# A change to a kernel

A Trainium2 kernel in Tile. Each change is traced through the code before it is run; then its result is given, and at the end why.

## The inputs

From the reference program:

~~~python
D_MODEL = 1024
BATCH = 1
SEQ = 256
DEPTH = 2
PLE_DIM = 256
BLOCK = 128
EPS = 1e-6
ROPE_THETA = 10000.0
MLA_HEADS = 8
MLA_Q_LORA = 384
MLA_KV_LORA = 256
MLA_NOPE = 64
MLA_ROPE = 32
MLA_V = 64
MLA_IN = MLA_Q_LORA + MLA_KV_LORA + MLA_ROPE
MLA_OUT = MLA_HEADS * MLA_V
DIFF_HEADS = 4
DIFF_QK = 64
DIFF_V = 2 * DIFF_QK
DIFF_QK_W = DIFF_HEADS * 2 * DIFF_QK
DIFF_IN = 2 * DIFF_QK_W + DIFF_HEADS * DIFF_V
DIFF_OUT = DIFF_HEADS * DIFF_V
SB_HEADS = 8
SB_DIM = 64
SB_W = SB_HEADS * SB_DIM
SB_IN = 3 * SB_W
SB_OUT = SB_W
D_IN = MLA_IN + DIFF_IN + SB_IN
N_BRANCH = 3
D_FF = 2816
kernel_name = "hybrid_mla_diff_stickbreak_macaron_ple"
~~~

The reference program's inputs, by name, type and shape:

~~~text
x: float32 [1, 256, 1024]
p: float32 [2, 1, 256, 256]
g_ffn1: float32 [2, 1024]
w1_a: float32 [2, 1024, 2816]
w3_a: float32 [2, 1024, 2816]
w2_a: float32 [2, 2816, 1024]
g_mix: float32 [2, 1024]
w_in: float32 [2, 1024, 3744]
g_cq: float32 [2, 384]
g_ckv: float32 [2, 256]
w_uq: float32 [2, 384, 768]
w_ukv: float32 [2, 256, 1024]
lambda_q1: float32 [2, 64]
lambda_k1: float32 [2, 64]
lambda_q2: float32 [2, 64]
lambda_k2: float32 [2, 64]
g_subln: float32 [2, 128]
w_o_mla: float32 [2, 512, 1024]
w_o_diff: float32 [2, 512, 1024]
w_o_sb: float32 [2, 512, 1024]
w_branch_gate: float32 [2, 1024, 3072]
w_out: float32 [2, 1024, 1024]
g_ffn2: float32 [2, 1024]
w1_b: float32 [2, 1024, 2816]
w3_b: float32 [2, 1024, 2816]
w2_b: float32 [2, 2816, 1024]
g_ple: float32 [2, 1024]
w_ple_gate: float32 [2, 1024, 1024]
w_ple_proj: float32 [2, 256, 1024]
g_final: float32 [1024]
~~~

## The kernel

This version passes the check below.

~~~python
import math
from contextlib import ExitStack
import concourse.bass as bass
import concourse.tile as tile
from concourse import mybir
from concourse._compat import with_exitstack
F32 = mybir.dt.float32
F32R = mybir.dt.float32r
AF = mybir.ActivationFunctionType
ALU = mybir.AluOpType
PSUM = bass.MemoryType.PSUM
P = 128
L = 2
S = 256
TB = S // P
D = 1024
KT = D // P
FF = 2816
FC = 256
NFC = FF // FC
EPS = 1e-6
NEG = -1.0e30
MLA_H, DIFF_H, SB_H = 8, 4, 8
ROPE_T = 10000.0
U = 1024
@with_exitstack
def trunk(ctx: ExitStack, tc: tile.TileContext, a: dict, out: bass.AP):
    nc = tc.nc
    V, A, G, PE = nc.vector, nc.scalar, nc.gpsimd, nc.tensor
    cp = ctx.enter_context(tc.tile_pool(name="cp", bufs=1))
    wp = ctx.enter_context(tc.tile_pool(name="wp", bufs=1))
    sp = ctx.enter_context(tc.tile_pool(name="sp", bufs=6))
    ps = ctx.enter_context(tc.tile_pool(name="ps", bufs=2, space=PSUM))
    n_tile = [0]
    def nm(s):
        n_tile[0] += 1
        return f"{s}_{n_tile[0]}"
    def const(name, shape):
        t = cp.tile(shape, F32, tag=name, name=name)
        tc.keep_in_program_order(nc.sync.dma_start(t, a[name]))
        return t
    xhi = cp.tile([P, TB, KT, P], F32R, tag="xhi", name="xhi")
    xlo = cp.tile([P, TB, KT, P], F32R, tag="xlo", name="xlo")
    h = [cp.tile([P, D], F32, tag=f"h{tb}", name=f"h{tb}") for tb in range(TB)]
    A.preload_act_table_set("silu_and_others")
    gcol = const("gcol", [P, L, 4, KT])
    late = [
        ("gmla", [P, L, 5]), ("gsub", [P, L]), ("ropec", [P, TB, 32]), ("ropes", [P, TB, 32]),
        ("lamv", [P, L, 4, 64]), ("maskm", [P, 384]), ("biasd", [P, DIFF_H, 384]), ("masks", [P, 384]), ("tri", [P, P]),
    ]
    ones = cp.tile([P, P], F32, tag="ones", name="ones")
    G.memset(ones, 1.0)
    nones = cp.tile([P, P], F32R, tag="nones", name="nones")
    A.mul(nones, ones, -1.0)
    mhalf = cp.tile([P, 1], F32, tag="mhalf", name="mhalf")
    G.memset(mhalf, -0.5)
    def load(src, n=U, pool=None, step=U):
        raw = wp.tile([P, U], F32, tag="raw", name=nm("raw"), bufs=4)
        if pool is None:
            hi = wp.tile([P, U], F32R, tag="whi", name=nm("whi"), bufs=7)
            lo = wp.tile([P, U], F32R, tag="wlo", name=nm("wlo"), bufs=7)
        else:
            hi = pool.tile([P, U], F32R, tag="whi", name=nm("whi"), bufs=4)
            lo = pool.tile([P, U], F32R, tag="wlo", name=nm("wlo"), bufs=4)
        for i in range(0, n, step):
            c = slice(i, min(i + step, n))
            nc.sync.dma_start(raw[:, c], src[:, c])
            A.copy(hi[:, c], raw[:, c])
            V.tensor_tensor(out=lo[:, c], in0=raw[:, c], in1=hi[:, c].bitcast(F32), op=ALU.subtract)
        return hi, lo
    def mm3(o, lhs, rhs, first, last):
        PE.matmul(o, lhs[0], rhs[0], start=first, stop=False)
        PE.matmul(o, lhs[0], rhs[1], start=False, stop=False)
        PE.matmul(o, lhs[1], rhs[0], start=False, stop=last)
    def bank(tag, bufs):
        return ps.tile([P, 512], F32, tag=tag, name=nm(tag), bufs=bufs)
    def bank_mm():
        return bank("mm", 2)
    def bank_tr():
        return bank("tr", 2)
    def bank_acc():
        return bank("acc", 4)
    def x_at(tb, kt):
        return xhi[:, tb, kt, :], xlo[:, tb, kt, :]
    def small(name, w=1):
        return sp.tile([P, w], F32, tag=f"sm{w}", name=nm(name), bufs=12)
    def scratch():
        return sp.tile([P, 512], F32, tag="xg", name=nm("xg"), bufs=2)
    def rsqrt_mean(ss, d):
        m = small("ms")
        G.tensor_scalar(out=m, in0=ss, scalar1=1.0 / d, scalar2=EPS, op0=ALU.mult, op1=ALU.add)
        r = sp.tile([P, 1], F32, tag="rr", name=nm("r"), bufs=24)
        G.tensor_tensor(out=r, in0=m, in1=mhalf, op=ALU.pow)
        return r
    def split_T(t, hi, lo):
        A.copy(hi, t)
        V.tensor_tensor(out=lo, in0=t, in1=hi.bitcast(F32), op=ALU.subtract)
    def split_g(src, hi, lo, g):
        A.activation(hi, src, AF.Copy, scale=g)
        V.scalar_tensor_tensor(
            out=lo, in0=src, scalar=g, in1=hi.bitcast(F32), op0=ALU.mult, op1=ALU.subtract,
        )
    def norm_T(tb, g):
        for n in range(2):
            t = bank_tr()
            for j in range(4):
                k = 4 * n + j
                PE.transpose(t[:, j * P : (j + 1) * P], h[tb][:, k * P : (k + 1) * P], ident)
            xg = scratch()
            x4 = xg.rearrange("p (j t) -> p j t", j=4)
            gb = g[:, 4 * n : 4 * n + 4, None].to_broadcast([P, 4, P])
            V.tensor_tensor(out=x4, in0=t.rearrange("p (j t) -> p j t", j=4), in1=gb, op=ALU.mult)
            split_T(x4, xhi[:, tb, 4 * n : 4 * n + 4, :], xlo[:, tb, 4 * n : 4 * n + 4, :])
    def norm_r(tb, cuts=(0, 512, D)):
        n = len(cuts) - 1
        ss = small("ss", n)
        for i in range(n):
            junk = sp.tile([P, 512], F32, tag="junk", name=nm("junk"), bufs=1)
            w = cuts[i + 1] - cuts[i]
            A.activation(junk[:, :w], h[tb][:, cuts[i] : cuts[i + 1]], AF.Square, accum_out=ss[:, i : i + 1])
        part = ss[:, 0:1]
        for i in range(1, n - 1):
            t = small("ss1")
            G.tensor_tensor(out=t, in0=part, in1=ss[:, i : i + 1], op=ALU.add)
            part = t
        t = small("ss1")
        G.tensor_scalar(out=t, in0=part, scalar1=1.0 / D, scalar2=EPS, op0=ALU.mult, op1=ALU.add)
        m = small("ms")
        G.tensor_scalar(out=m, in0=ss[:, n - 1 : n], scalar1=1.0 / D, scalar2=t, op0=ALU.mult, op1=ALU.add)
        rr = sp.tile([P, 1], F32, tag="rr", name=nm("r"), bufs=24)
        G.tensor_tensor(out=rr, in0=m, in1=mhalf, op=ALU.pow)
        return rr
    pend = []
    def settle():
        while pend:
            pend.pop()()
    def ffn(li, w13, w2, r, g, first=False, aside=None):
        with tc.tile_pool(name=nm("fp"), bufs=3) as fp:
            if first:
                sq, un0 = start(fp)
            acc = []
            ffT = {}
            def up(c):
                nonlocal r
                un = un0 if first and c == 0 else [load(w13[li, c, i]) for i in range(4)]
                fhi = fp.tile([P, 2, S], F32R, tag="fhi", name=nm("fhi"), bufs=4)
                flo = fp.tile([P, 2, S], F32R, tag="flo", name=nm("flo"), bufs=4)
                ffT[c] = (fhi, flo)
                prs = []
                for tb in range(TB):
                    o = bank_mm()
                    for kt in range(KT):
                        w = [x[:, (kt % 2) * 512 : (kt % 2) * 512 + 512] for x in un[kt // 2]]
                        mm3(o, x_at(tb, kt), w, kt == 0, kt == KT - 1)
                        if kt == 1:
                            settle()
                    if r is None:
                        r = start_r(sq)
                    act = fp.tile([P, FC], F32, tag="act", name=nm("act"))
                    A.activation(act, o[:, :FC], AF.Silu, scale=r[tb])
                    pr = fp.tile([P, FC], F32, tag="pr", name=nm("pr"), bufs=4)
                    V.scalar_tensor_tensor(
                        out=pr, in0=o[:, FC:], scalar=r[tb], in1=act, op0=ALU.mult, op1=ALU.mult
                    )
                    prs.append(pr)
                return prs
            def turn(c, prs):
                fhi, flo = ffT[c]
                t = bank_tr()
                for tb in range(TB):
                    for j in range(2):
                        PE.transpose(t[:, j * S + tb * P : j * S + (tb + 1) * P], prs[tb][:, j * P : (j + 1) * P], ident)
                split_T(t.rearrange("p (j t) -> p j t", j=2), fhi, flo)
            def load2(cs):
                return {c: [load(w2[li, 2 * c + j]) for j in range(2)] for c in cs}
            def down(cs, un, tb, n):
                for c in cs:
                    for j in range(2):
                        kt = 2 * c + j
                        f = [x[:, j, tb * P : (tb + 1) * P] for x in ffT[c]]
                        w = [x[:, n * 512 : (n + 1) * 512] for x in un[c][j]]
                        mm3(acc[2 * tb + n], f, w, kt == 0, kt == 2 * NFC - 1)
            prs = {}
            for c in range(NFC):
                prs[c] = up(c)
                if first and c == 1:
                    soon()
                if first and c == 3:
                    later()
                if c == 5 and aside is not None:
                    aside()
                if c == 1:
                    acc.extend(bank_acc() for _ in range(4))
                if c >= 1:
                    turn(c - 1, prs[c - 1])
                if c >= 2:
                    un = load2([c - 2])
                    for tb in range(TB):
                        for n in range(2):
                            down([c - 2], un, tb, n)
            turn(NFC - 1, prs[NFC - 1])
            cs = [NFC - 2, NFC - 1]
            un = load2(cs)
            ro = []
            for tb in range(TB):
                for n in range(2):
                    down(cs, un, tb, n)
                    hn = h[tb][:, n * 512 : (n + 1) * 512]
                    V.scalar_tensor_tensor(
                        out=hn, in0=acc[2 * tb + n], scalar=0.5, in1=hn, op0=ALU.mult, op1=ALU.add
                    )
                    if tb == 1 and n == 0:
                        norm_T(0, g)
                ro.append(norm_r(tb))
            pend.append(lambda: norm_T(1, g))
            return ro
    def mixer(li, r, g_next):
        with tc.tile_pool(name=nm("xp"), bufs=1) as xp, tc.tile_pool(name=nm("tp"), bufs=2) as tp:
            nr = []
            for tb in range(TB):
                t = sp.tile([P, 1], F32, tag="nr", name=nm("nr"), bufs=4)
                G.tensor_scalar(out=t, in0=r[tb], scalar1=-1.0, scalar2=0.0, op0=ALU.mult, op1=ALU.add)
                nr.append(t)
            HALF = (slice(0, P), slice(P, 3 * P))
            TOK = (slice(0, P), slice(P, 2 * P))
            made = {}
            def make_rbc():
                rbc = xp.tile([P, S], F32, tag="rbc", name=nm("rbc"))
                rbq = xp.tile([P, S], F32, tag="rbq", name=nm("rbq"))
                o = bank_tr()
                for tb in range(TB):
                    dg = scratch()[:, :P]
                    V.tensor_scalar_mul(dg, ident, r[tb])
                    PE.matmul(o[:, TOK[tb]], ones, dg, start=True, stop=True)
                A.copy(rbc, o[:, :S])
                A.mul(rbq, o[:, :S], 0.125)
                made["rbc"], made["rbq"] = rbc, rbq
            def make_lam():
                dots = small("dots", 2)
                j64 = sp.tile([P, 64], F32, tag="j64", name=nm("j64"), bufs=2)
                for i in range(2):
                    V.tensor_tensor(out=j64, in0=lamv[:, li, 2 * i, :], in1=lamv[:, li, 2 * i + 1, :], op=ALU.mult)
                    V.reduce_sum(dots[:, i : i + 1], j64, axis=mybir.AxisListType.X)
                ex = small("ex", 2)
                A.activation(ex, dots, AF.Exp)
                lam = sp.tile([P, 1], F32, tag="lam", name=nm("lam"), bufs=2)
                lam_init = 0.8 - 0.6 * math.exp(-0.3 * li)
                V.scalar_tensor_tensor(
                    out=lam, in0=ex[:, 0:1], scalar=lam_init, in1=ex[:, 1:2], op0=ALU.add, op1=ALU.subtract
                )
                gs = sp.tile([P, 1], F32, tag="gs", name=nm("gs"), bufs=2)
                V.tensor_scalar_mul(gs, gsub[:, li : li + 1], 1.0 - lam_init)
                made["lam"], made["gs"] = lam, gs
            def qk_proj(base, name):
                t = made[name] = xp.tile([P, 8, S], F32, tag="w0" if base else "w2", name=nm(name))
                for i in range(8):
                    w = load(a["wqk"][li, base + i])
                    o = bank_mm()
                    for kt in range(KT):
                        wl = [x[:, kt * P : (kt + 1) * P] for x in w]
                        xr = [xhi[:, :, kt, :], xlo[:, :, kt, :]]
                        mm3(o[:, :S].rearrange("p (b t) -> p b t", b=TB), wl, xr, kt == 0, kt == KT - 1)
                    V.tensor_tensor(out=t[:, i, :], in0=o[:, :S], in1=made["rbq" if i < 4 else "rbc"], op=ALU.mult)
                    yield 1
            def v_proj(i, name):
                v = made[name] = xp.tile([P, TB, 512], F32, tag="vA" if i else "vB", name=nm(name))
                un = [load(a["wv"][li, i, j]) for j in range(4)]
                for tb in range(TB):
                    o = bank_mm()
                    for kt in range(KT):
                        w = [x[:, (kt % 2) * 512 : (kt % 2) * 512 + 512] for x in un[kt // 2]]
                        mm3(o, x_at(tb, kt), w, kt == 0, kt == KT - 1)
                        if kt == 1:
                            settle()
                    A.mul(v[:, tb, :], o, r[tb])
                    yield 2
            def gates(b):
                for n in range(2):
                    gt = made["gate", b, n] = xp.tile([P, TB, 512], F32, tag="gate", name=nm("gate"), bufs=2)
                    un = [load(a["wg"][li, b, n, j]) for j in range(4)]
                    for tb in range(TB):
                        o = bank_mm()
                        for kt in range(KT):
                            w = [x[:, (kt % 2) * 512 : (kt % 2) * 512 + 512] for x in un[kt // 2]]
                            mm3(o, x_at(tb, kt), w, kt == 0, kt == KT - 1)
                        gb = gt[:, tb, :]
                        A.activation(gb, o, AF.Exp, scale=nr[tb])
                        A.activation(gb, gb, AF.Ln, bias=1.0)
                        A.activation(gb, gb, AF.Exp, scale=-1.0)
                        yield 2
            def proj_o(b, y):
                if b == 0:
                    made["merged"] = xp.tile([P, TB, D], F32, tag="w1", name=nm("merged"))
                merged = made["merged"]
                for n in range(2):
                    c = slice(n * 512, (n + 1) * 512)
                    gt = made["gate", b, n]
                    un = [load(a["wo"][li, b, n, j]) for j in range(2)]
                    for tb in range(TB):
                        o = bank_mm()
                        for kt in range(4):
                            w = [x[:, (kt % 2) * 512 : (kt % 2) * 512 + 512] for x in un[kt // 2]]
                            mm3(o, [x[:, kt, TOK[tb]] for x in y], w, kt == 0, kt == 3)
                        mc = merged[:, tb, c]
                        if b == 0:
                            V.tensor_tensor(out=mc, in0=o, in1=gt[:, tb, :], op=ALU.mult)
                        else:
                            t = scratch()
                            V.tensor_tensor(out=t, in0=o, in1=gt[:, tb, :], op=ALU.mult)
                            V.tensor_tensor(out=mc, in0=mc, in1=t, op=ALU.add)
                        yield 1
            def turn_merged(n):
                for tb in range(TB):
                    t = bank_tr()
                    for j in range(4):
                        k = 4 * n + j
                        PE.transpose(
                            t[:, j * P : (j + 1) * P], made["merged"][:, tb, k * P : (k + 1) * P], ident,
                        )
                    split_T(
                        t.rearrange("p (j t) -> p j t", j=4),
                        xhi[:, tb, 4 * n : 4 * n + 4, :], xlo[:, tb, 4 * n : 4 * n + 4, :],
                    )
            def mla_down():
                un = [load(a["wz"][li, i], 672) for i in range(KT)]
                cq2 = tp.tile([P, 2, 384], F32, tag="t2", name=nm("cq"), bufs=1)
                made["mla"] = []
                os = [[bank_acc(), bank_acc()] for _ in range(TB)]
                for kt in range(KT):
                    for tb in range(TB):
                        for i, (b0, b1) in enumerate(((0, 384), (384, 672))):
                            w = [x[:, b0:b1] for x in un[kt]]
                            mm3(os[tb][i][:, : b1 - b0], x_at(tb, kt), w, kt == 0, kt == KT - 1)
                for tb, o in enumerate(os):
                    cq = cq2[:, tb, :]
                    A.mul(cq, o[0][:, :384], r[tb])
                    ck = tp.tile([P, 288], F32, tag="ck", name=nm("ck"))
                    A.mul(ck, o[1][:, :288], r[tb])
                    junk = sp.tile([P, 512], F32, tag="junk", name=nm("junk"), bufs=1)
                    s = small("ssq", 2)
                    A.activation(junk[:, :384], cq, AF.Square, accum_out=s[:, 0:1])
                    A.activation(junk[:, :256], ck[:, :256], AF.Square, accum_out=s[:, 1:2])
                    made["mla"].append((cq, ck, rsqrt_mean(s[:, 0:1], 384), rsqrt_mean(s[:, 1:2], 256)))
            def mla_turn():
                cqT = [xp.tile([P, 4, S], F32R, tag=t, name=nm("cqT")) for t in ("yh1", "yl1")]
                ckT = [xp.tile([P, 2, S], F32R, tag=f"ckT{i}", name=nm("ckT")) for i in range(2)]
                made["cqT"], made["ckT"] = cqT, ckT
                for j in range(5):
                    t = bank_tr()
                    for tb in range(TB):
                        cq, ck = made["mla"][tb][:2]
                        src = cq[:, j * P : (j + 1) * P] if j < 3 else ck[:, (j - 3) * P : (j - 2) * P]
                        PE.transpose(t[:, TOK[tb]], src, ident)
                    hi, lo = [x[:, j % 3, :] for x in (cqT if j < 3 else ckT)]
                    split_g(t[:, :S], hi, lo, gmla[:, li, j : j + 1])
                    if j % 2:
                        yield
            def rope(dst, src, tb, nh):
                c, s = ropec[:, tb, None, :], ropes[:, tb, None, :]
                if nh > 1:
                    c, s = c.to_broadcast([P, nh, 32]), s.to_broadcast([P, nh, 32])
                t = tp.tile([P, MLA_H, 32], F32, tag="rt", name=nm("rt"), bufs=1)[:, :nh, :]
                V.tensor_tensor(out=t[:, :, 0:16], in0=src[:, :, 16:32], in1=s[:, :, 0:16], op=ALU.mult)
                V.tensor_tensor(out=t[:, :, 16:32], in0=src[:, :, 0:16], in1=s[:, :, 16:32], op=ALU.mult)
                V.tensor_tensor(out=dst, in0=src, in1=c, op=ALU.mult)
                V.tensor_tensor(out=dst, in0=dst, in1=t, op=ALU.add)
            def mla_up(tb):
                if tb == 0:
                    made["uq"] = [load(a["wuq"][li, i], 768) for i in range(3)]
                    made["ukv"] = [load(a["wukv"][li, i]) for i in range(2)]
                    for k, t in (("qT", "w0"), ("kT", "w1")):
                        made[k] = xp.tile([P, MLA_H, S], F32, tag=t, name=nm(k))[:96]
                    made["vA"] = xp.tile([P, TB, 512], F32, tag="vA", name=nm("vA"))
                _, ck, rq, rkv = made["mla"][tb]
                qf = tp.tile([P, MLA_H, 96], F32, tag="t0", name=nm("qf"), bufs=1)
                for u in range(2):
                    o = bank_mm()
                    for kt in range(3):
                        w = [x[:, u * 384 : (u + 1) * 384] for x in made["uq"][kt]]
                        mm3(o[:, :384], [x[:, kt, TOK[tb]] for x in made["cqT"]], w, kt == 0, kt == 2)
                    A.mul(qf[:, 4 * u : 4 * u + 4, :], o[:, :384].rearrange("p (h d) -> p h d", h=4), rq)
                rope(qf[:, :, 64:96], qf[:, :, 64:96], tb, MLA_H)
                kf = tp.tile([P, MLA_H, 96], F32, tag="t1", name=nm("kf"), bufs=1)
                kr = tp.tile([P, 1, 32], F32, tag="kr", name=nm("kr"), bufs=1)
                rope(kr, ck[:, 256:288].rearrange("p (o d) -> p o d", o=1), tb, 1)
                V.tensor_copy(kf[:, :, 64:96], kr.to_broadcast([P, MLA_H, 32]))
                for u in range(2):
                    o = bank_mm()
                    for kt in range(2):
                        w = [x[:, u * 512 : (u + 1) * 512] for x in made["ukv"][kt]]
                        mm3(o, [x[:, kt, TOK[tb]] for x in made["ckT"]], w, kt == 0, kt == 1)
                    if u == 0:
                        A.mul(kf[:, :, 0:64], o.rearrange("p (h d) -> p h d", h=MLA_H), rkv)
                    else:
                        A.mul(made["vA"][:, tb, :], o, rkv)
                made["qkf"] = qf, kf
            def mla_heads(tb, part):
                for f, fT in (list(zip(made["qkf"], (made["qT"], made["kT"])))[part],):
                    for u in range(2):
                        t = bank_tr()
                        for j in range(4):
                            PE.transpose(t[:96, j * P : (j + 1) * P], f[:, 4 * u + j, :], ident)
                        src = t[:96, :].rearrange("p (j t) -> p j t", j=4)
                        if u == 0:
                            A.copy(fT[:, 4 * u : 4 * u + 4, TOK[tb]], src)
                        else:
                            V.tensor_copy(fT[:, 4 * u : 4 * u + 4, TOK[tb]], src)
            def scores(q, k):
                o = bank_acc()
                PE.matmul(o[:, 0:P], q[:, 0:P], k[:, 0:P], start=True, stop=True)
                PE.matmul(o[:, P : 3 * P], q[:, P : 2 * P], k, start=True, stop=True)
                return o
            def softmax_exp(o, bias, scale):
                e = tp.tile([P, 384], F32, tag="e", name=nm("e"), bufs=4)
                mx = small("mx", 2)
                for i, c in enumerate(HALF):
                    V.tensor_tensor_reduce(
                        out=e[:, c], in0=o[:, c], in1=bias[:, c], scale=1.0, scalar=-3.0e38,
                        op0=ALU.add, op1=ALU.max, accum_out=mx[:, i : i + 1],
                    )
                nmx = small("nmx", 2)
                V.tensor_scalar_mul(nmx, mx, -scale)
                sm = small("sum", 2)
                for i, c in enumerate(HALF):
                    A.activation(
                        e[:, c], e[:, c], AF.Exp, bias=nmx[:, i : i + 1], scale=scale,
                        accum_out=sm[:, i : i + 1],
                    )
                rs = small("rs", 2)
                V.reciprocal(rs, sm)
                return e, rs
            def transposed(e):
                t = bank_tr()
                for j in range(3):
                    PE.transpose(t[:, j * P : (j + 1) * P], e[:, j * P : (j + 1) * P], ident)
                eT = tp.tile([P, 384], F32, tag="eT", name=nm("eT"), bufs=3)
                A.copy(eT, t[:, :384])
                return eT
            def av_T(o, rows, v, c, eT):
                vv = [v[:, tb, c] for tb in range(TB)]
                PE.matmul(o[rows, 0 : 2 * P], vv[0], eT[:, 0 : 2 * P], start=True, stop=False)
                PE.matmul(o[rows, P : 2 * P], vv[1], eT[:, 2 * P : 3 * P], start=False, stop=True)
            def mla_head(hh, y):
                e, rs = softmax_exp(scores(made["qT"][:, hh, :], made["kT"][:, hh, :]), maskm, 96.0**-0.5)
                for j, c in enumerate(HALF):
                    V.tensor_scalar_mul(e[:, c], e[:, c], rs[:, j : j + 1])
                yield
                eT = transposed(e)
                yield
                if hh % 2 == 0:
                    made["oyA"] = bank_acc()
                oy, i = made["oyA"], 64 * (hh % 2)
                av_T(oy, slice(i, i + 64), made["vA"], slice(64 * hh, 64 * hh + 64), eT)
                if hh % 2:
                    split_T(oy[:, :S], y[0][:, hh // 2, :], y[1][:, hh // 2, :])
            def diff_head(hh, y):
                qk, v = made["dqk"], made["vB"]
                os = [bank_acc(), bank_acc()]
                for part in range(2):
                    for c in range(2):
                        rows = slice(64 * c, 64 * c + 64)
                        q, k = qk[rows, hh, TOK[part]], qk[rows, 4 + hh, : (part + 1) * P]
                        PE.matmul(os[c][:, HALF[part]], q, k, start=True, stop=True)
                (e0, r0), (e1, r1) = [softmax_exp(o, biasd[:, hh, :], 1.0) for o in os]
                r1l = small("r1l", 2)
                V.tensor_scalar_mul(r1l, r1, made["lam"])
                for j, c in enumerate(HALF):
                    V.tensor_scalar_mul(e1[:, c], e1[:, c], r1l[:, j : j + 1])
                    V.scalar_tensor_tensor(
                        out=e0[:, c], in0=e0[:, c], scalar=r0[:, j : j + 1], in1=e1[:, c],
                        op0=ALU.mult, op1=ALU.subtract,
                    )
                yield
                eT = transposed(e0)
                yield
                oy = bank_acc()
                vv = [v[:, tb, hh * P : (hh + 1) * P] for tb in range(TB)]
                PE.matmul(oy[:, 0:P], eT[:, 0:P], vv[0], start=True, stop=True)
                PE.matmul(oy[:, P : 2 * P], eT[:, P : 2 * P], vv[0], start=True, stop=False)
                PE.matmul(oy[:, P : 2 * P], eT[:, 2 * P : 3 * P], vv[1], start=False, stop=True)
                on = scratch()[:, :S].rearrange("p (b t) -> p b t", b=TB)
                for tb in range(TB):
                    junk = sp.tile([P, 512], F32, tag="junk", name=nm("junk"), bufs=1)
                    s = small("sso")
                    A.activation(junk[:, :P], oy[:, TOK[tb]], AF.Square, accum_out=s)
                    V.tensor_scalar_mul(on[:, tb, :], oy[:, TOK[tb]], rsqrt_mean(s, P))
                yield
                t = bank_tr()
                for tb in range(TB):
                    PE.transpose(t[:, TOK[tb]], on[:, tb, :], ident)
                gs = made["gs"]
                A.activation(y[0][:, hh, :], t[:, :S], AF.Copy, scale=gs)
                V.scalar_tensor_tensor(
                    out=y[1][:, hh, :], in0=t[:, :S], scalar=gs, in1=y[0][:, hh, :].bitcast(F32),
                    op0=ALU.mult, op1=ALU.subtract,
                )
            def sb_pair(hp, y):
                W = 384
                qk, v = made["sqk"], made["vC"]
                x = tp.tile([P, 2, W], F32, tag="t0", name=nm("sx"), bufs=1)
                os = [bank_acc(), bank_acc()]
                for part, c in enumerate((slice(0, 2 * P), slice(2 * P, W))):
                    for i in range(2):
                        rows = slice(64 * i, 64 * i + 64)
                        k, q = qk[rows, 4 + hp, TOK[part]], qk[rows, hp, part * P :]
                        PE.matmul(os[i][:, c], k, q, start=True, stop=True)
                for i in range(2):
                    V.tensor_tensor(out=x[:, i, :], in0=os[i][:, :W], in1=masks, op=ALU.add)
                t = tp.tile([P, 2, W], F32, tag="t1", name=nm("st"), bufs=1)
                A.activation(t, x, AF.Abs)
                A.activation(t, t, AF.Exp, scale=-1.0)
                A.activation(t, t, AF.Ln, bias=1.0)
                lb = tp.tile([P, 2, W], F32, tag="t2" if hp % 2 else "t3", name=nm("slb"), bufs=1)
                V.scalar_tensor_tensor(out=lb, in0=x, scalar=0.0, in1=t, op0=ALU.min, op1=ALU.subtract)
                V.scalar_tensor_tensor(out=x, in0=x, scalar=0.0, in1=t, op0=ALU.max, op1=ALU.add)
                xs = []
                for i in range(2):
                    xs.append([tp.tile([P, W], F32R, tag="e", name=nm("sxs"), bufs=4) for _ in range(2)])
                    split_T(x[:, i, :], *xs[i])
                yield
                for i in range(2):
                    o = bank_acc()
                    for j, xx in enumerate(xs[i]):
                        PE.matmul(o[:, :W], tri, xx, start=j == 0, stop=False)
                        PE.matmul(o[:, P : 2 * P], nones, xx[:, 2 * P : W], start=False, stop=j == 1)
                    V.tensor_tensor(out=lb[:, i, :], in0=o[:, :W], in1=lb[:, i, :], op=ALU.add)
                    A.activation(lb[:, i, :], lb[:, i, :], AF.Exp)
                yield
                oy = bank_tr()
                for i in range(2):
                    hh = 2 * hp + i
                    av_T(oy, slice(64 * i, 64 * i + 64), v, slice(64 * hh, 64 * hh + 64), lb[:, i, :])
                split_T(oy[:, :S], y[0][:, hp, :], y[1][:, hp, :])
            def chain(*gs):
                for g in gs:
                    yield from g
            def fill(g, n):
                while n > 0:
                    k = next(g, None)
                    if k is None:
                        return
                    n -= k
            def pipeline(heads, g, n):
                live, heads = [], list(heads)
                while live or heads:
                    live = [x for x in live if next(x, 0) is None]
                    if heads:
                        live.append(heads.pop(0))
                        next(live[-1])
                    fill(g, n.pop(0) if len(n) > 1 else n[0])
            y0 = [xp.tile([P, 4, S], F32R, tag=t, name=nm("yA")) for t in ("yh0", "yl0")]
            fill(v_proj(0, "vB"), 99)
            make_rbc()
            mla_down()
            tc.keep_in_program_order(A.preload_act_table_set("natural_log_exp_and_others"))
            make_lam()
            f = chain(qk_proj(0, "dqk"), gates(0))
            for _ in mla_turn():
                fill(f, 1)
            fill(f, 1)
            mla_up(0)
            fill(f, 1)
            mla_heads(0, 0)
            fill(f, 1)
            mla_heads(0, 1)
            mla_up(1)
            mla_heads(1, 0)
            fill(f, 1)
            mla_heads(1, 1)
            pipeline([mla_head(hh, y0) for hh in range(MLA_H)], f, [1, 1, 1, 1, 1, 1, 1, 2])
            fill(f, 99)
            y1 = [xp.tile([P, 4, S], F32R, tag=t, name=nm("yB")) for t in ("yh1", "yl1")]
            f = chain(qk_proj(8, "sqk"), v_proj(1, "vC"), proj_o(0, y0))
            pipeline([diff_head(hh, y1) for hh in range(DIFF_H)], f, [2, 3, 3, 3, 2])
            fill(f, 99)
            y2 = xp.tile([P, 8, S], F32R, tag="w2", name=nm("yC"))
            y2 = (y2[:, 0:4, :], y2[:, 4:8, :])
            f = chain(gates(1), proj_o(1, y1), gates(2))
            pipeline([sb_pair(hp, y2) for hp in range(SB_H // 2)], f, [5, 4, 4, 3, 2])
            fill(f, 99)
            f = proj_o(2, y2)
            fill(f, 2)
            wo = [load(a["wout"][li, 0, j]) for j in range(4)]
            fill(f, 1)
            turn_merged(0)
            fill(f, 99)
            def half(o, un, tb, part, hook=None):
                for kt in range(4 * part, 4 * part + 4):
                    w = [x[:, (kt % 2) * 512 : (kt % 2) * 512 + 512] for x in un[kt // 2]]
                    mm3(o, x_at(tb, kt), w, kt == 0, kt == KT - 1)
                    if hook is not None and kt == 2:
                        hook()
            os = [bank_acc() for _ in range(TB)]
            for part in range(2):
                for tb in range(TB):
                    half(os[tb], wo, tb, part)
                    if part:
                        V.tensor_tensor(out=h[tb][:, 0:512], in0=os[tb], in1=h[tb][:, 0:512], op=ALU.add)
                if part == 0:
                    turn_merged(1)
            ro = []
            un = [load(a["wout"][li, 1, j]) for j in range(4)]
            for tb in range(TB):
                o = bank_acc()
                half(o, un, tb, 0, (lambda: norm_T(0, g_next)) if tb else None)
                half(o, un, tb, 1)
                V.tensor_tensor(out=h[tb][:, 512:D], in0=o, in1=h[tb][:, 512:D], op=ALU.add)
                ro.append(norm_r(tb))
            pend.append(lambda: norm_T(1, g_next))
            return ro
    def ple_in(li, pool):
        pT = [pool.tile([P, 2, S], F32R, tag=f"pT{i}", name=nm("pT")) for i in range(2)]
        praw = pool.tile([P, 2, S], F32, tag="praw", name=nm("praw"))
        nc.sync.dma_start(praw, a["pT"][li])
        split_T(praw, *pT)
        return pT
    def ple(li, r, g_next, pT):
        last = g_next is None
        with tc.tile_pool(name=nm("pp"), bufs=1) as pp:
            tc.keep_in_program_order(A.preload_act_table_set("sigmoid_and_others"))
            pe = pp.tile([P, TB, D], F32, tag="pe", name=nm("pe"))
            un = [load(a["wpe"][li, j]) for j in range(2)]
            for tb in range(TB):
                for n in range(2):
                    o = bank_acc()
                    for kt in range(2):
                        w = [x[:, n * 512 : (n + 1) * 512] for x in un[kt]]
                        mm3(o, [x[:, kt, tb * P : (tb + 1) * P] for x in pT], w, kt == 0, kt == 1)
                    A.copy(pe[:, tb, n * 512 : (n + 1) * 512], o)
                    settle()
            def part(tb, n, c0, c1, un, hook=None):
                o = bank_mm()[:, : c1 - c0]
                for kt in range(KT):
                    w = [x[:, (kt % 2) * 512 + c0 : (kt % 2) * 512 + c1] for x in un[kt // 2]]
                    mm3(o, x_at(tb, kt), w, kt == 0, kt == KT - 1)
                    if hook is not None and kt == 4:
                        hook()
                sg = pp.tile([P, 512], F32, tag="sg", name=nm("sg"), bufs=2)[:, : c1 - c0]
                A.activation(sg, o, AF.Sigmoid, scale=r[tb])
                c = slice(n * 512 + c0, n * 512 + c1)
                V.tensor_tensor(out=sg, in0=sg, in1=pe[:, tb, c], op=ALU.mult)
                V.tensor_tensor(out=h[tb][:, c], in0=h[tb][:, c], in1=sg, op=ALU.add)
            if not last:
                ro = []
                for n in range(2):
                    un = [load(a["wpg"][li, n, j]) for j in range(4)]
                    for tb in range(TB):
                        part(tb, n, 0, 512, un, (lambda: norm_T(0, g_next)) if n and tb else None)
                        if n == 1:
                            ro.append(norm_r(tb))
                pend.append(lambda: norm_T(1, g_next))
                return ro
            gf = pp.tile([P, D], F32, tag="gf", name="gf")
            nc.scalar.dma_start(gf, a["gf"].to_broadcast([P, D]))
            uns = [[load(a["wpg"][li, n, j], pool=pp if n else None) for j in range(4)] for n in range(2)]
            for tb in range(TB):
                part(tb, 0, 0, 512, uns[0])
                o = pp.tile([P, D], F32, tag="of", name=nm("of"), bufs=2)
                hg = pp.tile([P, 512], F32, tag="hg", name=nm("hg"))
                V.tensor_tensor(out=hg, in0=h[tb][:, 0:512], in1=gf[:, 0:512], op=ALU.mult)
                if tb == 0:
                    part(tb, 1, 0, 512, uns[1])
                    rr = norm_r(tb)
                else:
                    part(tb, 1, 0, 256, uns[1])
                    part(tb, 1, 256, 512, uns[1])
                    rr = norm_r(tb, (0, 512, 768, D))
                A.mul(o[:, 0:512], hg, rr)
                nc.scalar.dma_start(out[tb * P : (tb + 1) * P, 0:512], o[:, 0:512])
                V.scalar_tensor_tensor(
                    out=o[:, 512:D], in0=h[tb][:, 512:D], scalar=rr, in1=gf[:, 512:D], op0=ALU.mult, op1=ALU.mult,
                )
                nc.sync.dma_start(out[tb * P : (tb + 1) * P, 512:D], o[:, 512:D])
    def start(pool):
        warm = bank_tr()
        for i in range(10):
            PE.matmul(warm[:, :P], ones, ones, start=i == 0, stop=i == 9)
        un, sq = [], []
        for k in range(0, KT, 2):
            t = pool.tile([P, 2, S], F32, tag="xraw", name=nm("xraw"), bufs=4)
            nc.sync.dma_start(t, a["xT"][:, k : k + 2, :])
            q = pool.tile([P, 2, S], F32, tag="xsq", name=nm("xsq"), bufs=4)
            for j in range(2):
                split_g(
                    t[:, j, :].rearrange("p (b t) -> p b t", b=TB), xhi[:, :, k + j, :], xlo[:, :, k + j, :],
                    gcol[:, 0, 0, k + j : k + j + 1],
                )
            un.append(load(a["w13a"][0, 0, k // 2], step=512))
            if k < KT - 2:
                A.activation(q, t, AF.Square)
            else:
                V.tensor_tensor(out=q, in0=t, in1=t, op=ALU.mult)
            sq.append(q)
        return sq, un
    def start_r(sq):
        for t in sq[1:]:
            G.tensor_tensor(out=sq[0], in0=sq[0], in1=t, op=ALU.add)
        o = bank_acc()
        for tb in range(TB):
            for j in range(2):
                PE.matmul(o[:, tb : tb + 1], sq[0][:, j, tb * P : (tb + 1) * P], ones[:, 0:1], start=j == 0, stop=j == 1)
        ss = small("ss0", 2)
        V.tensor_copy(ss, o[:, 0:2])
        return [rsqrt_mean(ss[:, tb : tb + 1], D) for tb in range(TB)]
    def soon():
        nonlocal ident
        ident = const("ident", [P, P])
        for tb in range(TB):
            tc.keep_in_program_order(nc.sync.dma_start(h[tb], a["x"][tb * P : (tb + 1) * P, :]))
    def later():
        nonlocal gmla, gsub, ropec, ropes, lamv, maskm, biasd, masks, tri
        gmla, gsub, ropec, ropes, lamv, maskm, biasd, masks, t = [const(*x) for x in late]
        tri = cp.tile([P, P], F32R, tag="trir", name="trir")
        A.copy(tri, t)
    ident = gmla = gsub = ropec = ropes = lamv = maskm = biasd = masks = tri = None
    r = None
    for li in range(L):
        g = [gcol[:, li, j, :] for j in range(4)]
        r = ffn(li, a["w13a"], a["w2a"], r, g[1], first=li == 0)
        r = mixer(li, r, g[2])
        with tc.tile_pool(name=nm("pi"), bufs=1) as pi:
            pT = []
            r = ffn(li, a["w13b"], a["w2b"], r, g[3], aside=lambda: pT.extend(ple_in(li, pi)))
            r = ple(li, r, gcol[:, li + 1, 0, :] if li + 1 < L else None, pT)
def _layout(i):
    import numpy as np
    f = {k: np.asarray(v) for k, v in i.items()}
    c = np.ascontiguousarray
    o = {}
    o["x"] = c(f["x"].reshape(S, D))
    o["xT"] = c(f["x"].reshape(S, KT, P).transpose(2, 1, 0))
    o["pT"] = c(f["p"].reshape(L, S, 2, P).transpose(0, 3, 2, 1))
    def tiles(w, kk, ncol):
        l, k, n = w.shape
        w = w.reshape(l, k // (P * kk), kk, P, n // ncol, ncol)
        return c(w.transpose(0, 4, 1, 3, 2, 5).reshape(l, n // ncol, k // (P * kk), P, kk * ncol))
    for s in "ab":
        w1 = f[f"w1_{s}"].reshape(L, D, NFC, FC)
        w3 = f[f"w3_{s}"].reshape(L, D, NFC, FC)
        o[f"w13{s}"] = tiles(np.concatenate([w1, w3], 3).reshape(L, D, 2 * FF), 2, 512)
        o[f"w2{s}"] = c(f[f"w2_{s}"].reshape(L, 2 * NFC, P, D))
    win = f["w_in"]
    o["wz"] = c(win[:, :, :672].reshape(L, KT, P, 672))
    dq, dk, dv = (win[:, :, 672 + 512 * j : 672 + 512 * (j + 1)] for j in range(3))
    sq, sk, sv = (win[:, :, 2208 + 512 * j : 2208 + 512 * (j + 1)] for j in range(3))
    o["wqk"] = tiles(np.concatenate([dq, dk, sq, sk], 2), 8, 128)[:, :, 0]
    o["wv"] = tiles(np.concatenate([dv, sv], 2), 2, 512)
    o["wuq"] = c(f["w_uq"].reshape(L, 3, P, 768))
    o["wukv"] = c(f["w_ukv"].reshape(L, 2, P, MLA_H, 2, 64).transpose(0, 1, 2, 4, 3, 5).reshape(L, 2, P, D))
    wo = np.stack([f["w_o_mla"], f["w_o_diff"], f["w_o_sb"]], 1).reshape(L * 3, 512, D)
    o["wo"] = tiles(wo, 2, 512).reshape(L, 3, 2, 2, P, U)
    o["wg"] = tiles(f["w_branch_gate"], 2, 512).reshape(L, 3, 2, 4, P, U)
    o["wout"] = tiles(f["w_out"], 2, 512)
    o["wpg"] = tiles(f["w_ple_gate"], 2, 512)
    o["wpe"] = c(f["w_ple_proj"].reshape(L, 2, P, D))
    g4 = np.stack([f["g_ffn1"], f["g_mix"], f["g_ffn2"], f["g_ple"]], 1)
    o["gcol"] = c(g4.reshape(L, 4, KT, P).transpose(3, 0, 1, 2))
    gm = np.concatenate([f["g_cq"], f["g_ckv"]], 1)
    o["gmla"] = c(gm.reshape(L, 5, P).transpose(2, 0, 1))
    o["gsub"] = c(f["g_subln"].T)
    o["gf"] = c(f["g_final"].reshape(1, D))
    lv = np.stack([f["lambda_q1"], f["lambda_k1"], f["lambda_q2"], f["lambda_k2"]], 1)
    o["lamv"] = c(np.broadcast_to(lv[None], (P, L, 4, 64)))
    f4 = np.float32
    half = 16
    freqs = (1.0 / (f4(ROPE_T) ** (np.arange(half, dtype=f4) / f4(half)))).astype(f4)
    ang = np.arange(S, dtype=f4)[:, None] * freqs[None, :]
    cos, sin = np.cos(ang).astype(f4), np.sin(ang).astype(f4)
    o["ropec"] = c(np.concatenate([cos, cos], 1).reshape(TB, P, 32).transpose(1, 0, 2))
    o["ropes"] = c(np.concatenate([-sin, sin], 1).reshape(TB, P, 32).transpose(1, 0, 2))
    q = np.arange(P)
    causal = np.where(q[None, :] <= q[:, None], 0.0, NEG).astype(f4)
    zero = np.zeros((P, P), f4)
    o["maskm"] = np.concatenate([causal, zero, causal], 1)
    dist = np.concatenate([q[:, None] - q[None, :], q[:, None] - q[None, :] + P, q[:, None] - q[None, :]], 1)
    slopes = 2.0 ** (-8.0 * np.arange(1, DIFF_H + 1) / DIFF_H)
    bias = np.where(dist[None] >= 0, -slopes[:, None, None] * dist[None], NEG)
    o["biasd"] = c(bias.transpose(1, 0, 2).astype(f4))
    strict = np.where(q[:, None] < q[None, :], 0.0, NEG).astype(f4)
    o["masks"] = np.concatenate([strict, zero, strict], 1)
    o["tri"] = np.where(q[:, None] > q[None, :], -1.0, 0.0).astype(f4)
    o["ident"] = np.eye(P, dtype=f4)
    return o
def kernel(**inputs):
    import numpy as np
    import concourse.bacc as bacc
    from concourse.bass_utils import run_bass_kernel_spmd
    nc = bacc.Bacc("TRN2", target_bir_lowering=False, num_devices=1)
    arrays, aps = {}, {}
    for name, v in _layout(inputs).items():
        arrays[f"in_{name}"] = v
        aps[name] = nc.dram_tensor(f"in_{name}", list(v.shape), mybir.dt.from_np(v.dtype), kind="ExternalInput").ap()
    out = nc.dram_tensor("out_0", [S, D], F32, kind="ExternalOutput").ap()
    with tile.TileContext(nc) as tc:
        trunk(tc, aps, out)
    r = run_bass_kernel_spmd(nc, [arrays], core_ids=[0])
    return r.results[0]["out_0"].reshape(np.asarray(inputs["x"]).shape)
~~~

## The check

Each version is built for the chip and then run in the instruction-level simulator with its race detector on. The run must end, and the outputs must be finite and agree with the reference within bounds. A version can fail by a data race, a semaphore race, a deadlock, NaN or inf, wrong values, a read of memory that it has not written, or a refusal by the build. The simulator fills memory that was never written with NaN and refuses most reads of bytes that still belong to an earlier tile. Tile gives a tile its slot at its first write; tiles of one tag take their slots in the order in which the code first writes them, while other ready work may be reordered; a deadlock over slots is found when the kernel is built.

## Change 1, to the kernel above

~~~diff
--- before.py
+++ after.py
@@ -22,6 +22,7 @@
 NEG = -1.0e30
 MLA_H, DIFF_H, SB_H = 8, 4, 8
 ROPE_T = 10000.0
+SLOPE = [2.0 ** (-8.0 * (j + 1) / DIFF_H) for j in range(DIFF_H)]
 U = 1024
 @with_exitstack
 def trunk(ctx: ExitStack, tc: tile.TileContext, a: dict, out: bass.AP):
@@ -46,7 +47,7 @@
     gcol = const("gcol", [P, L, 4, KT])
     late = [
         ("gmla", [P, L, 5]), ("gsub", [P, L]), ("ropec", [P, TB, 32]), ("ropes", [P, TB, 32]),
-        ("lamv", [P, L, 4, 64]), ("maskm", [P, 384]), ("biasd", [P, DIFF_H, 384]), ("masks", [P, 384]), ("tri", [P, P]),
+        ("lamv", [P, L, 4, 64]), ("maskm", [P, 384]), ("biasd", [P, 384]), ("masks", [P, 384]), ("tri", [P, P]),
     ]
     ones = cp.tile([P, P], F32, tag="ones", name="ones")
     G.memset(ones, 1.0)
@@ -216,25 +217,18 @@
             return ro
     def mixer(li, r, g_next):
         with tc.tile_pool(name=nm("xp"), bufs=1) as xp, tc.tile_pool(name=nm("tp"), bufs=2) as tp:
-            nr = []
-            for tb in range(TB):
-                t = sp.tile([P, 1], F32, tag="nr", name=nm("nr"), bufs=4)
-                G.tensor_scalar(out=t, in0=r[tb], scalar1=-1.0, scalar2=0.0, op0=ALU.mult, op1=ALU.add)
-                nr.append(t)
             HALF = (slice(0, P), slice(P, 3 * P))
             TOK = (slice(0, P), slice(P, 2 * P))
             made = {}
             def make_rbc():
                 rbc = xp.tile([P, S], F32, tag="rbc", name=nm("rbc"))
-                rbq = xp.tile([P, S], F32, tag="rbq", name=nm("rbq"))
                 o = bank_tr()
                 for tb in range(TB):
                     dg = scratch()[:, :P]
                     V.tensor_scalar_mul(dg, ident, r[tb])
                     PE.matmul(o[:, TOK[tb]], ones, dg, start=True, stop=True)
                 A.copy(rbc, o[:, :S])
-                A.mul(rbq, o[:, :S], 0.125)
-                made["rbc"], made["rbq"] = rbc, rbq
+                made["rbc"] = rbc
             def make_lam():
                 dots = small("dots", 2)
                 j64 = sp.tile([P, 64], F32, tag="j64", name=nm("j64"), bufs=2)
@@ -260,7 +254,10 @@
                         wl = [x[:, kt * P : (kt + 1) * P] for x in w]
                         xr = [xhi[:, :, kt, :], xlo[:, :, kt, :]]
                         mm3(o[:, :S].rearrange("p (b t) -> p b t", b=TB), wl, xr, kt == 0, kt == KT - 1)
-                    V.tensor_tensor(out=t[:, i, :], in0=o[:, :S], in1=made["rbq" if i < 4 else "rbc"], op=ALU.mult)
+                    sc = 1.0 if i >= 4 else 0.125 if base else 0.125 / SLOPE[i]
+                    V.scalar_tensor_tensor(
+                        out=t[:, i, :], in0=o[:, :S], scalar=sc, in1=made["rbc"], op0=ALU.mult, op1=ALU.mult
+                    )
                     yield 1
             def v_proj(i, name):
                 v = made[name] = xp.tile([P, TB, 512], F32, tag="vA" if i else "vB", name=nm(name))
@@ -274,20 +271,25 @@
                             settle()
                     A.mul(v[:, tb, :], o, r[tb])
                     yield 2
-            def gates(b):
+            def gates(b, ready):
                 for n in range(2):
-                    gt = made["gate", b, n] = xp.tile([P, TB, 512], F32, tag="gate", name=nm("gate"), bufs=2)
+                    gt = made["gate", b, n] = xp.tile([P, TB, 512], F32, tag="gate", name=nm("gate"), bufs=4)
                     un = [load(a["wg"][li, b, n, j]) for j in range(4)]
                     for tb in range(TB):
                         o = bank_mm()
                         for kt in range(KT):
                             w = [x[:, (kt % 2) * 512 : (kt % 2) * 512 + 512] for x in un[kt // 2]]
                             mm3(o, x_at(tb, kt), w, kt == 0, kt == KT - 1)
-                        gb = gt[:, tb, :]
-                        A.activation(gb, o, AF.Exp, scale=nr[tb])
-                        A.activation(gb, gb, AF.Ln, bias=1.0)
-                        A.activation(gb, gb, AF.Exp, scale=-1.0)
+                        if ready:
+                            A.activation(gt[:, tb, :], o, AF.Sigmoid, scale=r[tb])
+                        else:
+                            A.mul(gt[:, tb, :], o, r[tb])
                         yield 2
+            def squash(b):
+                for n in range(2):
+                    gt = made["gate", b, n]
+                    for tb in range(TB):
+                        A.activation(gt[:, tb, :], gt[:, tb, :], AF.Sigmoid)
             def proj_o(b, y):
                 if b == 0:
                     made["merged"] = xp.tile([P, TB, D], F32, tag="w1", name=nm("merged"))
@@ -334,7 +336,7 @@
                 for tb, o in enumerate(os):
                     cq = cq2[:, tb, :]
                     A.mul(cq, o[0][:, :384], r[tb])
-                    ck = tp.tile([P, 288], F32, tag="ck", name=nm("ck"))
+                    ck = tp.tile([P, 384], F32, tag="e", name=nm("ck"), bufs=4)[:, :288]
                     A.mul(ck, o[1][:, :288], r[tb])
                     junk = sp.tile([P, 512], F32, tag="junk", name=nm("junk"), bufs=1)
                     s = small("ssq", 2)
@@ -461,7 +463,7 @@
                         rows = slice(64 * c, 64 * c + 64)
                         q, k = qk[rows, hh, TOK[part]], qk[rows, 4 + hh, : (part + 1) * P]
                         PE.matmul(os[c][:, HALF[part]], q, k, start=True, stop=True)
-                (e0, r0), (e1, r1) = [softmax_exp(o, biasd[:, hh, :], 1.0) for o in os]
+                (e0, r0), (e1, r1) = [softmax_exp(o, biasd, SLOPE[hh]) for o in os]
                 r1l = small("r1l", 2)
                 V.tensor_scalar_mul(r1l, r1, made["lam"])
                 for j, c in enumerate(HALF):
@@ -552,9 +554,8 @@
             fill(v_proj(0, "vB"), 99)
             make_rbc()
             mla_down()
-            tc.keep_in_program_order(A.preload_act_table_set("natural_log_exp_and_others"))
-            make_lam()
-            f = chain(qk_proj(0, "dqk"), gates(0))
+            tc.keep_in_program_order(A.preload_act_table_set("sigmoid_and_others"))
+            f = chain(gates(0, True), qk_proj(0, "dqk"))
             for _ in mla_turn():
                 fill(f, 1)
             fill(f, 1)
@@ -567,6 +568,8 @@
             mla_heads(1, 0)
             fill(f, 1)
             mla_heads(1, 1)
+            tc.keep_in_program_order(A.preload_act_table_set("natural_log_exp_and_others"))
+            make_lam()
             pipeline([mla_head(hh, y0) for hh in range(MLA_H)], f, [1, 1, 1, 1, 1, 1, 1, 2])
             fill(f, 99)
             y1 = [xp.tile([P, 4, S], F32R, tag=t, name=nm("yB")) for t in ("yh1", "yl1")]
@@ -575,9 +578,13 @@
             fill(f, 99)
             y2 = xp.tile([P, 8, S], F32R, tag="w2", name=nm("yC"))
             y2 = (y2[:, 0:4, :], y2[:, 4:8, :])
-            f = chain(gates(1), proj_o(1, y1), gates(2))
+            f = chain(gates(1, False), gates(2, False))
             pipeline([sb_pair(hp, y2) for hp in range(SB_H // 2)], f, [5, 4, 4, 3, 2])
             fill(f, 99)
+            tc.keep_in_program_order(A.preload_act_table_set("sigmoid_and_others"))
+            squash(1)
+            fill(proj_o(1, y1), 99)
+            squash(2)
             f = proj_o(2, y2)
             fill(f, 2)
             wo = [load(a["wout"][li, 0, j]) for j in range(4)]
@@ -773,9 +780,7 @@
     zero = np.zeros((P, P), f4)
     o["maskm"] = np.concatenate([causal, zero, causal], 1)
     dist = np.concatenate([q[:, None] - q[None, :], q[:, None] - q[None, :] + P, q[:, None] - q[None, :]], 1)
-    slopes = 2.0 ** (-8.0 * np.arange(1, DIFF_H + 1) / DIFF_H)
-    bias = np.where(dist[None] >= 0, -slopes[:, None, None] * dist[None], NEG)
-    o["biasd"] = c(bias.transpose(1, 0, 2).astype(f4))
+    o["biasd"] = c(np.where(dist >= 0, -dist, NEG).astype(f4))
     strict = np.where(q[:, None] < q[None, :], 0.0, NEG).astype(f4)
     o["masks"] = np.concatenate([strict, zero, strict], 1)
     o["tri"] = np.where(q[:, None] > q[None, :], -1.0, 0.0).astype(f4)
~~~

### Trace

1. The diff, hunk by hunk.
   - `SLOPE`: four Python floats.
   - `late`: `biasd` shrinks from `[P, 4, 384]` to `[P, 384]`.
   - `nr` tiles and `rbq` go; `make_rbc` keeps only `rbc`.
   - `qk_proj`: the evacuation becomes one `scalar_tensor_tensor` with scalar `sc`.
   - `gates(b, ready)`: tag `gate` goes to `bufs=4`; Sigmoid, or a plain scaled copy.
   - `squash(b)`: a new Sigmoid in place over the gate tiles.
   - `ck`: moves to tag `e` (4 slots of `[P, 384]`), sliced to 288.
   - `diff_head`: `softmax_exp(o, biasd, SLOPE[hh])`.
   - The first `f` becomes `chain(gates(0, True), qk_proj(0, "dqk"))`; the table preloads and `make_lam()` move.
   - Last part: `chain(gates(1, False), gates(2, False))`, then `squash(1)`, `proj_o(1, y1)`, `squash(2)`.
   - `_layout`: `biasd` becomes the unscaled distance mask.

2. `biasd` and `SLOPE`. Do the scores keep their values? For `base == 0`, q rows are scaled by 0.125/SLOPE[i], with i the head, since `diff_head` reads `qk[rows, hh, ...]`. The sum is qk·0.125/s − dist, and `softmax_exp` multiplies by `scale` = s both in the Exp and in `nmx`. The result is qk·0.125 − s·dist, the old value. For head 3, s = 2^-8, and the masked entry becomes −1e30/256, about −3.9e27, whose Exp is 0. The const tile is `[P, 384]` and the new array is `[128, 384]`. For `base == 8`, sc is 0.125 for i < 4 and 1.0 above, as before. Values agree.

3. The `scalar_tensor_tensor` operands in `qk_proj`. It has one PSUM input (`o`) and one SBUF input (`rbc`), with an SBUF output on VectorE. The PSUM page of the Trainium skill allows VectorE at most one PSUM tensor input, so the operand set is legal. `rbc` is written by `A.copy` in `make_rbc()` before the first trip.

4. Space in the mixer, in bytes per partition, small tiles rounded to 32.
   - `cp`: xhi, xlo, h 24576; gcol 256; gmla 64; gsub 32; ropes 512; lamv 2048; three masks 4608; five 512 tiles 2560; mhalf 32: 34688.
   - `wp`: 16384 + 28672 + 28672 = 73728.
   - `sp`: 384 + 4096 + 768 + 2048 + 384 + 384 + 512 + 64 + 64 = 8704.
   - `xp`: rbc 1024, w0/w1/w2 24576, vA/vB 8192, gate 16384, four y tiles 16384, ckT 4096: 70656.
   - `tp`: t0 to t3 12288, e 6144, rt 1024, kr 128, eT 4608: 24192.
   - Total 211968, against about 212,800. The growth is 8192 − 1024 − 2304 − 4608 − 128 = 128 bytes, so it fits.

5. `ck` in tag `e`. Do two long-lived `ck` tiles starve the heads? Their last readers are in `mla_turn` and `mla_up(0)`/`mla_up(1)`, all written before the first `softmax_exp`. Nothing else takes `e` in between, so 2 of 4 slots are held and then freed. This one closes.

6. Tag `gate` at 4 slots. `gates(0)` takes two, read by `proj_o(0, y0)` in the diff pipeline. `gates(1)` takes the other two, and `gates(2)` reuses the first two, whose readers are already past. `squash` works in place after its writes and before `proj_o`. No cycle arises here.

7. The first `f`, with weight slots counted. `load` with no pool takes one `whi` and one `wlo` slot, seven of each. `gates` does `un = [load(a["wg"][li, b, n, j]) for j in range(4)]` once per n and holds all four over both trips of `tb`, because each trip reads `un[0]` to `un[3]`. It does `yield 2` after each `tb`. In `fill(g, 1)` one `next` returns 2, n becomes −1, and the loop stops: one `tb` per fill.

8. The suspension points. `mla_turn` yields for `j % 2`, at j = 1 and j = 3.
   - fill 1: gates n=0, 4 loads, tb=0.
   - fill 2: n=0, tb=1; those four tiles see their last reader.
   - fill 3 (the plain `fill(f, 1)` after the loop): n=1, 4 new loads, tb=0; the generator is suspended.
   - `mla_up(0)` follows, with n=1, tb=1 not yet written. It comes only at fill 4, after `mla_up(0)`.

9. Do the weights of `mla_up(0)` fit beside them? `made["uq"]` loads 3 and `made["ukv"]` loads 2. Held: 4 (gates n=1) + 3 (uq) = 7 of 7. `ukv[0]` needs an eighth `whi` slot. The uq tiles are read again in `mla_up(1)`, further on, and the four gate tiles are freed only by the gates n=1, tb=1 matmuls. In the old order `qk_proj` stood here, one load per yield with no tile kept across a yield, so 3 + 2 left two slots to cycle.

10. Could the scheduler run the gates n=1, tb=1 matmuls early and free the slots? They write a `bank_mm()` tile, tag `mm`, 2 slots. In code order the `mm` tiles are: gates n=1 tb=0; uq u=0; uq u=1; ukv u=0; ukv u=1; gates n=1 tb=1. Tiles of one tag are first written in code order, so the gates bank cannot be first written before the two ukv banks. The first ukv matmul, `mm3(o, ..., w, kt == 0, kt == 1)`, reads `made["ukv"][0]`, whose load waits for a slot. The circle is: ukv load → slot of a gates n=1 weight → gates tb=1 matmuls → `mm` order → ukv matmuls → ukv load. Reordering other ready work does not open it.

11. Can any slot come free elsewhere? The tiles of `mla_down` and of gates n=0 are released before this, and that release is already counted: the seven occupants are exactly the n=1 four and the uq three. uq waits on `mla_up(1)`, beyond the block. `wlo` has the same count.

12. The remaining places, briefly. In the last pipeline `sb_pair` loads no weights, so `gates(1)`/`gates(2)` suspended with four weights block nobody. `make_lam()` still runs before the first `diff_head`. Moved table preloads change which set is active; Sigmoid and Exp both remain functions of ScalarE.

13. Weighing. The values hold, the space fits with about 800 bytes to spare, and tags `gate` and `e` drain. The slot circle of steps 9 and 10 depends on no timing and is met in the first mixer. The forecast is a deadlock over slots of `whi`/`wlo` and `mm`, found when the kernel is built.

Verdict before the run: it deadlocks (chance of passing: 5 in 100).

### Result

The version deadlocked.

~~~text
DeadlockException: Deadlock detected!
Tile whi_452_2094 (needed by I-2097, InstTensorCopy from kernel.py::69) is waiting for a slot of tag 'whi' of pool 'wp' (bufs=7); all of that tag's slots are held by whi_430_2026, whi_433_2032, whi_436_2038, whi_439_2044, whi_443_2076, whi_446_2082, whi_449_2088.
Tile raw_507_2380 (needed by I-2383, InstDMACopy from kernel.py::68) is waiting for a slot of tag 'raw' of pool 'wp' (bufs=4); all of that tag's slots are held by raw_451_2093, raw_454_2099, raw_473_2199, raw_490_2307.
If the tiles on a line above must be live at the same time, raise bufs= for their tag or give some of them another tag.
  line 799, in kernel: with tile.TileContext(nc) as tc:
~~~

## Trying a fix

Steps 8 to 10 found it. Counting `nm` calls, whi_430 to whi_439 are the four gate weights of n=1, whi_443 to whi_449 are `uq`, and waiting whi_452 is `ukv[0]`. raw_451 and raw_454 belong to `ukv`. Both gate trips must precede `mla_up(0)`.

~~~diff
--- before.py
+++ after.py
@@ -559,5 +559,5 @@
             for _ in mla_turn():
                 fill(f, 1)
-            fill(f, 1)
+            fill(f, 3)
             mla_up(0)
             fill(f, 1)
~~~

`fill(f, 3)` takes two yields of 2, so the n=1 gate weights get their last readers before `mla_up(0)`. Then `uq` and `ukv` hold 5 of 7 slots, and `qk_proj` cycles one load through the other two, as before the change. No tile is added, so step 4's total of 211968 bytes stands. The other suspended generators face no such loads: `wout` plus `proj_o` makes 6. The remaining risk is a hidden fault in later code. Chance of passing: 88 in 100.

The patched version passed the check.

The run confirms that with both n=1 trips before `mla_up(0)` the slots drain, and the values, space and later gate traffic hold in the check; the patched version was not run on a chip. The patch cures the fault, giving up the gate trip as filler after `mla_up(0)`. "Both gate trips must precede `mla_up(0)`" is too strong: starting n=1 after `mla_up(1)` would free the slots too. No hunk is proven alone.

## Why change 1 failed

The deciding rule is the first-write order of tiles of one tag, stated in the check, with `bufs=7` from the code: a weight tile whose last reader writes a later `mm` bank cannot be freed in time for a load that the first write of an earlier `mm` bank needs. Before the change, `f = chain(qk_proj(0, "dqk"), gates(0))` protected these lines: the fills before the first head pipeline reached only `qk_proj`, which keeps no weight across a yield.

On a chip. The build stops while the instructions are being ordered, so no program exists and nothing reaches a chip.

The trace in hindsight. The forecast of a deadlock was right. Steps 8 to 10 decided it, and they hold. The message lists seven `whi` holders in two groups of four and three, as step 11 said. The result settles the question in step 10 about reordering. The trace named no second fault, and the run of the patched version showed none. Step 2's values and the later gate traffic of steps 6 and 12 were first run to the end there, and they passed.

To carry over. When a generator keeps tiles across a `yield`, count their slots together with the most slots of that tag that the code between its two halves holds at once. Where the sum exceeds `bufs`, check whether the second half, which frees the kept tiles, must wait for that code, for instance through the first-write order of a shared tag.
